# A change to a kernel

A Trainium2 kernel in Tile for eight cores. Each change is traced through the code before it is run; then its result is given, and at the end why.

## The inputs

From the reference program:

~~~python
D_MODEL = 2048
BATCH = 1
SEQ = 256
DEPTH = 1
CHUNK = 64
D_MIX = D_MODEL
D_LRU = D_MIX // 2
D_CONV = D_MIX - D_LRU
LRU_HEADS = 16
LRU_HEAD_DIM = D_LRU // LRU_HEADS
LRU_C = 8.0
LRU_CONV_W = 4
CONF_GROUPS = 16
CONF_CONV_W = 31
N_GROUPS = 4
EXPERTS_PER_GROUP = 8
TOP_K = 2
D_EXPERT = D_MODEL // 4
LN_EPS = 1e-5
DN_ALPHA = (2 * DEPTH) ** 0.25
DN_BETA = (8 * DEPTH) ** -0.25
kernel_name = "hymba_rglru_conformer_hiermoe_deepnorm"
_drawn_inputs = setup_float32
def setup_float32(seed: int = 0) -> dict:
    key = jax.random.key(0)
    ks = jax.random.split(key, 32)
    f32 = jnp.float32
    L = DEPTH
    G, E, F = N_GROUPS, EXPERTS_PER_GROUP, D_EXPERT
    def nrm(k, shape, scale):
        return jax.random.normal(k, shape, f32) * scale
    u = jax.random.uniform(ks[10], (L, D_LRU), f32, 0.9, 0.999)
    s = u ** (1.0 / LRU_C)
    return {
        "x": nrm(ks[0], (BATCH, SEQ, D_MODEL), 1.0),
        "ln_in_g": 1.0 + nrm(ks[1], (D_MODEL,), 0.02),
        "ln_in_b": nrm(ks[2], (D_MODEL,), 0.02),
        "w_in": nrm(ks[3], (L, D_MODEL, 2 * D_LRU + 2 * D_CONV), D_MODEL ** -0.5),
        "lru_conv_w": nrm(ks[4], (L, LRU_CONV_W, D_LRU), LRU_CONV_W ** -0.5),
        "lru_conv_b": nrm(ks[5], (L, D_LRU), 0.02),
        "lru_w_a": nrm(ks[6], (L, LRU_HEADS, LRU_HEAD_DIM, LRU_HEAD_DIM), LRU_HEAD_DIM ** -0.5),
        "lru_b_a": nrm(ks[7], (L, D_LRU), 0.02),
        "lru_w_x": nrm(ks[8], (L, LRU_HEADS, LRU_HEAD_DIM, LRU_HEAD_DIM), LRU_HEAD_DIM ** -0.5),
        "lru_b_x": nrm(ks[9], (L, D_LRU), 0.02),
        "lru_lambda": jnp.log(s) - jnp.log1p(-s),
        "conf_conv_w": nrm(ks[11], (L, CONF_CONV_W, D_CONV), CONF_CONV_W ** -0.5),
        "conf_conv_b": nrm(ks[12], (L, D_CONV), 0.02),
        "conf_ln_g": 1.0 + nrm(ks[13], (L, D_CONV), 0.02),
        "conf_ln_b": nrm(ks[14], (L, D_CONV), 0.02),
        "w_out": nrm(ks[15], (L, D_MIX, D_MODEL), D_MIX ** -0.5 * DN_BETA),
        "ln1_g": 1.0 + nrm(ks[16], (L, D_MODEL), 0.02),
        "ln1_b": nrm(ks[17], (L, D_MODEL), 0.02),
        "router_group_w": nrm(ks[18], (L, D_MODEL, G), D_MODEL ** -0.5),
        "router_group_b": nrm(ks[19], (L, G), 0.01),
        "router_expert_w": nrm(ks[20], (L, D_MODEL, G * E), D_MODEL ** -0.5),
        "router_expert_b": nrm(ks[21], (L, G * E), 0.01),
        "exp_w_gate": nrm(ks[22], (L, G, E, D_MODEL, F), D_MODEL ** -0.5),
        "exp_w_up": nrm(ks[23], (L, G, E, D_MODEL, F), D_MODEL ** -0.5),
        "exp_w_down": nrm(ks[24], (L, G, E, F, D_MODEL), F ** -0.5 * DN_BETA),
        "ln2_g": 1.0 + nrm(ks[25], (L, D_MODEL), 0.02),
        "ln2_b": nrm(ks[26], (L, D_MODEL), 0.02),
    }
def setup_float32(seed=0):
    import zlib
    import numpy as np
    out = dict(_drawn_inputs(seed))
    spreads = {}
    factors = {'lru_b_a': 64.0,
     'lru_b_x': 64.0,
     'conf_conv_b': 4.98,
     'conf_ln_g': 7.349,
     'conf_ln_b': 20.042,
     'router_group_b': 21.624,
     'router_expert_b': 24.625,
     'ln2_g': 20.393,
     'ln2_b': 21.606,
     'lru_conv_b': 3.896}
    for name, (base, spread) in spreads.items():
        noise = np.random.default_rng([zlib.crc32(name.encode()), seed]).standard_normal(out[name].shape)
        drawn = base * np.exp(spread * noise) if base else spread * noise
        out[name] = __import__('jax').numpy.asarray(drawn.astype(out[name].dtype))
    for name, factor in factors.items():
        out[name] = (out[name] * factor).astype(out[name].dtype)
    return out
def setup_inputs():
    return {k: jnp.asarray(v).astype(jnp.bfloat16) for k, v in setup_float32(0).items()}
~~~

## The kernel

This version passes the check below.

~~~python
from contextlib import ExitStack
from concourse import mybir, bass
import concourse.tile as tile
BF = mybir.dt.bfloat16
F32 = mybir.dt.float32
ALU = mybir.AluOpType
ACT = mybir.ActivationFunctionType
AX = mybir.AxisListType
G8 = [list(range(8))]
ALL = ("core_a", "core_b", "hbm")
ALPHA = 2.0 ** 0.25
EPS = 1e-5
C = 96
NG = 4 * C // 128
BIG = 1e30
WINDOW = 4
def input_shard_spec():
    ch = (None, ALL)
    ch3 = (None, None, ALL)
    ex = (None, ("core_a", "core_b"), "hbm", None, None)
    return {
        "lru_conv_w": ch3,
        "lru_conv_b": ch,
        "lru_w_a": (None, ALL, None, None),
        "lru_b_a": ch,
        "lru_w_x": (None, ALL, None, None),
        "lru_b_x": ch,
        "lru_lambda": ch,
        "conf_conv_w": ch3,
        "conf_conv_b": ch,
        "conf_ln_g": ch,
        "conf_ln_b": ch,
        "w_out": ch3,
        "exp_w_gate": ex,
        "exp_w_up": ex,
        "exp_w_down": ex,
    }
def kernel(tc, ins, outs):
    nc = tc.nc
    with ExitStack() as st:
        st.enter_context(nc.allow_low_precision(reason="bf16 operands, fp32 accumulation"))
        st.enter_context(tc.manual_schedule())
        body(tc, nc, ins, outs[0], st)
def body(tc, nc, ins, out, st):
    V, S, P, T, SP = nc.vector, nc.scalar, nc.gpsimd, nc.tensor, nc.sync
    pid = nc.partition_id()
    big = st.enter_context(tc.tile_pool(name="big", bufs=1))
    wts = st.enter_context(tc.tile_pool(name="wts", bufs=8))
    tmp = st.enter_context(tc.tile_pool(name="tmp", bufs=1))
    con = st.enter_context(tc.tile_pool(name="con", bufs=1))
    psp = st.enter_context(tc.tile_pool(name="psp", bufs=8, space=bass.MemoryType.PSUM))
    def ps(shape, dt=F32, name="ps"):
        return psp.tile(shape, dt, name=name, tag="ps")
    def ct(name, shape, dt=F32):
        return con.tile([128] + list(shape), dt, name=name)
    def send(cc, sem, dst, src, pat, kw="repeat"):
        inc = cc.remote_dma_broadcast_einops(dst, src, remote_sem=sem, **{kw: pat})
        cc.wait_inc(sem, inc, acquire=[dst])
    x = big.tile([128, 2, 2048], BF, name="x", tag="T1")
    xv = ins["x"][0].rearrange("(p t) d -> t p d", t=2)
    for t in range(2):
        for hh in range(2):
            SP.dma_start(out=x[:, t, 1024 * hh:1024 * hh + 1024], in_=xv[t, :, 1024 * hh:1024 * hh + 1024])
    win = wts.tile([128, 16, 4, 128], BF, name="win", tag="w")
    w_in = ins["w_in"][0].rearrange("(k p) (j c) -> p k j c", p=128, j=4)
    for k in range(16):
        SP.dma_start(out=win[:, k], in_=w_in[:, k, :, bass.ds(pid * 128, 128)])
    prA = con.tile([32, 128], BF, name="prA")
    prB = con.tile([74, 128], BF, name="prB")
    offB = {}
    nB = 0
    def rowsB(key, ap, n, eng):
        nonlocal nB
        eng.dma_start(out=prB[nB:nB + n, :], in_=ap)
        offB[key] = nB
        nB += n
    S.dma_start(out=prA[0:16, :], in_=ins["ln_in_g"][:].rearrange("(k p) -> k p", p=128))
    S.dma_start(out=prA[16:32, :], in_=ins["ln_in_b"][:].rearrange("(k p) -> k p", p=128))
    rowsB("ccw", ins["conf_conv_w"][0], 31, S)
    rowsB("lcw", ins["lru_conv_w"][0], 4, S)
    rowsB("lcb", ins["lru_conv_b"][:], 1, S)
    rowsB("lba", ins["lru_b_a"][:], 1, S)
    rowsB("lbx", ins["lru_b_x"][:], 1, S)
    rowsB("lam", ins["lru_lambda"][:], 1, S)
    onesf = ct("onesf", [128])
    V.memset(onesf[:], 1.0)
    onesb = ct("onesb", [128], BF)
    V.memset(onesb[:], 1.0)
    epsc = ct("epsc", [2])
    V.memset(epsc[:, 0:1], EPS)
    V.memset(epsc[:, 1:2], 1e-30)
    neghalf = ct("neghalf", [2])
    V.memset(neghalf[:], -0.5)
    ones8 = con.tile([8, 128], F32, name="ones8")
    V.memset(ones8[:], 1.0 / 1024)
    dum = ct("dum", [4])
    S.activation(dum[:, 0:1], epsc[:, 0:1], ACT.Abs_reciprocal_sqrt)
    identf = ct("identf", [128])
    ident = ct("ident", [128], BF)
    P.affine_select(out=ident[:], in_=onesb[:], pattern=[[-1, 128]], compare_op=ALU.is_equal, fill=0.0, base=0, channel_multiplier=1)
    wbd = ct("wbd", [2, 128], BF)
    P.memset(wbd[:], 0.0)
    rowsB("ccb", ins["conf_conv_b"][:], 1, P)
    rowsB("clg", ins["conf_ln_g"][:], 1, P)
    rowsB("clb", ins["conf_ln_b"][:], 1, P)
    rowsB("l1g", ins["ln1_g"][0].rearrange("(k p) -> k p", p=128), 16, P)
    rowsB("l1b", ins["ln1_b"][0].rearrange("(k p) -> k p", p=128), 16, P)
    for m, key in enumerate(("lru_w_a", "lru_w_x")):
        for h in range(2):
            P.dma_start(out=wbd[64 * h:64 * h + 64, m, 64 * h:64 * h + 64], in_=ins[key][0, h])
    P.affine_select(out=identf[:], in_=onesf[:], pattern=[[-1, 128]], compare_op=ALU.is_equal, fill=0.0, base=0, channel_multiplier=1)
    ustr = ct("ustr", [128], BF)
    P.affine_select(out=ustr[:], in_=onesb[:], pattern=[[1, 128]], compare_op=ALU.is_gt, fill=0.0, base=0, channel_multiplier=-1)
    iota1 = ct("iota1", [C], BF)
    P.iota(iota1[:], pattern=[[1, C]], base=1, channel_multiplier=0, allow_small_or_imprecise_dtypes=True)
    desc = ct("desc", [2, 4])
    for g in range(4):
        P.memset(desc[:, :, g], 4.0 - g)
    own = ct("own", [2, 32], BF)
    P.memset(own[:], 0.0)
    selt = ct("selt", [2, 32], BF)
    P.memset(selt[:], 0.0)
    early = wts.tile([128, 16384 // 4], F32, name="early", tag="w")
    eoff = {}
    enext = [0]
    def ev(tag, n, dt=F32):
        words = n if dt == F32 else (n + 1) // 2
        if tag not in eoff:
            eoff[tag] = enext[0]
            enext[0] += words
        a = early[:, eoff[tag]:eoff[tag] + words]
        return a if dt == F32 else a.bitcast(dt)
    xo = ev("xo", 512, BF).rearrange("p (t d) -> p t d", t=2)
    for t in range(2):
        SP.dma_start(out=xo[:, t], in_=xv[t, :, bass.ds(pid * 256, 256)])
    lgo = ev("lgo", 512, BF).rearrange("p (t d) -> p t d", t=2)
    for m, key in enumerate(("ln_in_g", "ln_in_b")):
        SP.dma_start(out=lgo[:, m], in_=ins[key][bass.ds(pid * 256, 256)].unsqueeze(0).to_broadcast([128, 256]))
    wout = con.tile([128, 16, 256], BF, name="wout", tag="T5")
    for q in range(4):
        SP.dma_start(out=wout[:, 4 * q:4 * q + 4], in_=ins["w_out"][0].rearrange("(k p) c -> p k c", p=128)[:, 4 * q:4 * q + 4])
    gwg = tmp.tile([128, 16, 4], BF, name="gwg")
    SP.dma_start(out=gwg[:], in_=ins["router_group_w"][0].rearrange("(p k) g -> p k g", p=128))
    gwe = ev("gwe", 512, BF).rearrange("p (k g) -> p k g", k=16)
    SP.dma_start(out=gwe, in_=ins["router_expert_w"][0].rearrange("(p k) g -> p k g", p=128))
    gb16 = tmp.tile([128, 2, 16], BF, name="gb16")
    SP.dma_start(out=gb16[:, 0], in_=ins["ln1_g"][0].rearrange("(p k) -> p k", p=128))
    SP.dma_start(out=gb16[:, 1], in_=ins["ln1_b"][0].rearrange("(p k) -> p k", p=128))
    rbias = tmp.tile([128, 36], BF, name="rbias")
    SP.dma_start(out=rbias[:, 0:4], in_=ins["router_group_b"][:].to_broadcast([128, 4]))
    SP.dma_start(out=rbias[:, 4:36], in_=ins["router_expert_b"][:].to_broadcast([128, 32]))
    rwo = tmp.tile([128, 2, 36], BF, name="rwo")
    SP.dma_start(out=rwo[:, :, 0:4], in_=ins["router_group_w"][0, bass.ds(pid * 256, 256), :].rearrange("(k p) g -> p k g", p=128))
    SP.dma_start(out=rwo[:, :, 4:36], in_=ins["router_expert_w"][0, bass.ds(pid * 256, 256), :].rearrange("(k p) g -> p k g", p=128))
    pieces = []
    def bulk(o, i):
        d = SP.dma_start(out=o, in_=i)
        if len(pieces) >= WINDOW:
            tc.add_manual_dep(d.ins, pieces[-WINDOW].ins.name, mybir.DependencyInfo(mybir.DependencyClass.Sync, mybir.DependencyReason.DATA), reason="bound the bytes ahead of an exchange")
        pieces.append(d)
    wg, wu = [], []
    for e in range(4):
        for key, lst in (("exp_w_gate", wg), ("exp_w_up", wu)):
            w = wts.tile([128, 16, 512], BF, name=f"{key}{e}", tag="w")
            for q in range(8):
                bulk(w[:, 2 * q:2 * q + 2], ins[key][0, 0, e].rearrange("(k p) f -> p k f", p=128)[:, 2 * q:2 * q + 2])
            lst.append(w)
    xn = big.tile([128, 2, 2048], BF, name="xn", tag="T4")
    mv = ct("mv", [2, 2])
    rs_in = ct("rs_in", [2])
    bns = [tmp.tile([128, 4, 6], F32, name=f"bns{t}") for t in range(2)]
    for c in range(4):
        V.bn_stats(out=bns[0][:, c], in_=x[:, 0, 512 * c:512 * c + 512])
    V.bn_aggr(out=mv[:, 0], in_=bns[0][:].rearrange("p a b -> p (a b)"))
    hs = ct("hs", [6])
    S.activation(xn[:, 1, 0:1024], x[:, 1, 0:1024], ACT.Identity, scale=1.0 / 2048, accum_out=hs[:, 0:1])
    S.activation(rs_in[:, 0:1], mv[:, 0, 1:2], ACT.Abs_reciprocal_sqrt, bias=epsc[:, 0:1])
    S.activation(xn[:, 1, 0:1024], x[:, 1, 0:1024], ACT.Square, scale=2048.0 ** -0.5, accum_out=hs[:, 1:2])
    for c in range(2):
        V.bn_stats(out=bns[1][:, c], in_=x[:, 1, 1024 + 512 * c:1536 + 512 * c])
    V.bn_aggr(out=hs[:, 2:4], in_=bns[1][:, 0:2].rearrange("p a b -> p (a b)"))
    V.tensor_scalar(out=xn[:, 0], in0=x[:, 0], scalar1=mv[:, 0, 0:1], scalar2=rs_in[:, 0:1], op0=ALU.subtract, op1=ALU.mult)
    V.scalar_tensor_tensor(out=mv[:, 1, 0:1], in0=hs[:, 2:3], scalar=0.5, in1=hs[:, 0:1], op0=ALU.mult, op1=ALU.add)
    V.scalar_tensor_tensor(out=hs[:, 4:5], in0=hs[:, 2:3], scalar=hs[:, 2:3], in1=hs[:, 3:4], op0=ALU.mult, op1=ALU.add)
    V.scalar_tensor_tensor(out=hs[:, 4:5], in0=hs[:, 4:5], scalar=0.5, in1=hs[:, 1:2], op0=ALU.mult, op1=ALU.add)
    V.scalar_tensor_tensor(out=hs[:, 5:6], in0=mv[:, 1, 0:1], scalar=mv[:, 1, 0:1], in1=hs[:, 4:5], op0=ALU.mult, op1=ALU.subtract)
    S.activation(rs_in[:, 1:2], hs[:, 5:6], ACT.Abs_reciprocal_sqrt, scale=-1.0, bias=epsc[:, 0:1])
    V.tensor_scalar(out=xn[:, 1], in0=x[:, 1], scalar1=mv[:, 1, 0:1], scalar2=rs_in[:, 1:2], op0=ALU.subtract, op1=ALU.mult)
    pTA = ct("pTA", [32])
    pTB = ct("pTB", [106])
    ptA = ps([128, 32], BF, name="ptA")
    T.transpose(ptA[:], prA[:], ident[0:32, 0:32])
    V.tensor_copy(pTA[:], ptA[:])
    hT = big.tile([128, 16, 256], BF, name="hT", tag="T3")
    hTp = hT[:].rearrange("p k (b t) -> p k t b", t=2)
    def tok(ap, t):
        return ap[:, t::2]
    for kk in range(8):
        tp = ps([128, 2, 256], BF, name="tp")
        for k2 in range(2):
            for t in range(2):
                k = 2 * kk + k2
                T.transpose(tp[:, k2, 128 * t:128 * t + 128], xn[:, t, 128 * k:128 * k + 128], ident[:])
        V.tensor_scalar(out=hTp[:, 2 * kk], in0=tp[:, 0].rearrange("p (t b) -> p t b", t=2), scalar1=pTA[:, 2 * kk:2 * kk + 1], scalar2=pTA[:, 16 + 2 * kk:17 + 2 * kk], op0=ALU.mult, op1=ALU.add)
        S.activation(hTp[:, 2 * kk + 1], tp[:, 1].rearrange("p (t b) -> p t b", t=2), ACT.Identity, bias=pTA[:, 17 + 2 * kk:18 + 2 * kk], scale=pTA[:, 2 * kk + 1:2 * kk + 2])
    ptB = ps([128, 74], BF, name="ptB")
    T.transpose(ptB[:], prB[:], ident[0:74, 0:74])
    V.tensor_copy(pTB[:, 0:74], ptB[:])
    def pc(key, k=0):
        return pTB[:, offB[key] + k:offB[key] + k + 1]
    sm = ct("sm", [8])
    lam = pc("lam")
    V.tensor_scalar(out=sm[:, 0:1], in0=lam, scalar1=-1.0, scalar2=0.0, op0=ALU.mult, op1=ALU.max)
    V.scalar_tensor_tensor(out=sm[:, 1:2], in0=sm[:, 0:1], scalar=2.0, in1=lam, op0=ALU.mult, op1=ALU.add)
    S.activation(sm[:, 2:3], sm[:, 1:2], ACT.Exp, scale=-1.0)
    S.activation(sm[:, 3:4], sm[:, 2:3], ACT.Ln, bias=1.0)
    S.activation(dum[:, 1:2], epsc[:, 0:1], ACT.Tanh)
    hb = ct("hb", [4])
    V.tensor_scalar(out=hb[:, 0:2], in0=pTB[:, offB["lba"]:offB["lba"] + 2], scalar1=0.5, scalar2=None, op0=ALU.mult)
    V.tensor_scalar(out=hb[:, 2:4], in0=pTB[:, offB["clg"]:offB["clg"] + 2], scalar1=0.5, scalar2=None, op0=ALU.mult)
    diag = big.tile([128, 35, 128], BF, name="diag", tag="T4")
    for j in (31, 32, 33, 34, *range(31)):
        V.tensor_scalar(out=diag[:, j], in0=ident[:], scalar1=pc("ccw", j), scalar2=None, op0=ALU.mult)
    V.tensor_tensor(out=sm[:, 4:5], in0=sm[:, 0:1], in1=sm[:, 3:4], op=ALU.add)
    V.tensor_scalar(out=sm[:, 5:6], in0=sm[:, 4:5], scalar1=4.0, scalar2=None, op0=ALU.mult)
    V.tensor_scalar(out=sm[:, 6:7], in0=sm[:, 4:5], scalar1=-4.0, scalar2=None, op0=ALU.mult)
    zl = ps([128, 2, 256], name="zl")
    zc = ps([128, 2, 256], name="zc")
    for k in range(16):
        for i, j in enumerate((3, 2, 0, 1)):
            z = (zl, zc)[j // 2]
            T.matmul(z[:, j % 2], lhsT=win[:, k, j], rhs=hT[:, k], start=(k == 0 and i % 2 == 0), stop=(k == 15), skip_group_check=True)
    sta = tmp.tile([8, 512], F32, name="sta")
    mixa = [big.tile([128, 8, 256], BF, name=f"mixa{h}", tag=f"M{h}") for h in range(2)]
    rcvL = ct("rcvL", [8, 76])
    rcvS = big.tile([128, 8, 2, 256], BF, name="rcvS", tag="T1")
    cA = tc.collective(replica_groups=G8, shared_outs=[sta[:], mixa[0][:], mixa[1][:], rcvL[:], rcvS[:]], sems=5)
    cc = cA.__enter__()
    def f1k(name, shape=(128, 256), dt=F32, tag=None):
        a = ev(tag or name, shape[1] if len(shape) == 2 else shape[1] * shape[2], dt)
        return a if len(shape) == 2 else a.rearrange("p (a b) -> p a b", a=shape[1])
    xpad = f1k("xpad", (128, 259), BF)
    V.memset(xpad[:, 0:3], 0.0)
    bpad = f1k("bpad", (128, 286), BF)
    V.memset(bpad[:, 0:30], 0.0)
    tg = f1k("tg", tag="fa")
    S.activation(tg[:], zc[:, 1], ACT.Tanh, scale=0.5)
    V.tensor_copy(xpad[:, 3:259], zl[:, 0])
    V.scalar_tensor_tensor(out=bpad[:, 30:286], in0=tg[:], scalar=1.0, in1=zc[:, 0], op0=ALU.add, op1=ALU.mult)
    pl = ps([128, 256], name="pl")
    for j in range(4):
        T.matmul(pl[:], lhsT=diag[:, 31 + j], rhs=xpad[:, j:j + 256], start=(j == 0), stop=(j == 3))
    pcv = ps([128, 256], name="pcv")
    for j in range(10):
        T.matmul(pcv[:], lhsT=diag[:, j], rhs=bpad[:, j:j + 256], start=(j == 0), stop=False)
    gsq = f1k("gsq", tag="ff")
    S.activation(gsq[:], zl[:, 1], ACT.Square)
    aib = f1k("aib", dt=BF)
    S.activation(aib[:], pl[:], ACT.Identity, bias=pc("lcb"))
    pg = ps([128, 2, 256], name="pg")
    for m in range(2):
        T.matmul(pg[:, m], lhsT=wbd[:, m], rhs=aib[:], start=(m == 0), stop=(m == 1), skip_group_check=True)
    for j in range(10, 31):
        T.matmul(pcv[:], lhsT=diag[:, j], rhs=bpad[:, j:j + 256], start=False, stop=(j == 30))
    ai = f1k("ai", tag="fc")
    V.tensor_scalar(out=ai[:], in0=pl[:], scalar1=pc("lcb"), scalar2=None, op0=ALU.add)
    V.tensor_scalar(out=gsq[:], in0=gsq[:], scalar1=0.044715, scalar2=1.0, op0=ALU.mult, op1=ALU.add)
    V.tensor_tensor(out=gsq[:], in0=gsq[:], in1=zl[:, 1], op=ALU.mult)
    ho = tmp.tile([128, 2, 256], F32, name="ho")
    for t in range(2):
        V.tensor_scalar(out=ho[:, t], in0=xo[:, t], scalar1=mv[:, t, 0:1], scalar2=rs_in[:, t:t + 1], op0=ALU.subtract, op1=ALU.mult)
        V.scalar_tensor_tensor(out=ho[:, t], in0=ho[:, t], scalar=ALPHA, in1=lgo[:, 0], op0=ALU.mult, op1=ALU.mult)
        V.scalar_tensor_tensor(out=ho[:, t], in0=lgo[:, 1], scalar=ALPHA, in1=ho[:, t], op0=ALU.mult, op1=ALU.add)
    tr, ti = f1k("tr", tag="fa"), f1k("ti")
    S.activation(tr[:], pg[:, 0], ACT.Tanh, scale=0.5, bias=hb[:, 0:1])
    at, tt = f1k("at"), f1k("tt")
    S.activation(at[:], tr[:], ACT.Exp, scale=sm[:, 6:7], bias=sm[:, 6:7])
    S.activation(tt[:], tr[:], ACT.Tanh, scale=sm[:, 5:6], bias=sm[:, 5:6])
    S.activation(ti[:], pg[:, 1], ACT.Tanh, scale=0.5, bias=hb[:, 1:2])
    S.activation(gsq[:], gsq[:], ACT.Tanh, scale=0.7978845608028654)
    gl = f1k("gl")
    V.scalar_tensor_tensor(out=ai[:], in0=ti[:], scalar=1.0, in1=ai[:], op0=ALU.add, op1=ALU.mult)
    V.scalar_tensor_tensor(out=gl[:], in0=gsq[:], scalar=1.0, in1=zl[:, 1], op0=ALU.add, op1=ALU.mult)
    asq = f1k("asq", tag="ff2")
    V.tensor_tensor(out=asq[:], in0=at[:], in1=at[:], op=ALU.mult)
    V.scalar_tensor_tensor(out=tt[:], in0=asq[:], scalar=1.0, in1=tt[:], op0=ALU.add, op1=ALU.mult)
    bc = f1k("bc", (128, 2, 256))
    bcs = f1k("bcs", (128, 2, 256), BF)
    S.activation(bcs[:, 0], pcv[:], ACT.Identity, scale=0.5, bias=pc("ccb"))
    S.activation(bcs[:, 1], pcv[:], ACT.Square, scale=0.5, bias=pc("ccb"))
    V.tensor_scalar(out=bc[:, 0], in0=pcv[:], scalar1=0.5, scalar2=pc("ccb"), op0=ALU.mult, op1=ALU.add)
    pst = ps([1, 512], name="pst")
    T.matmul(pst[:], lhsT=onesb[:, 0:1], rhs=bcs[:].rearrange("p a b -> p (a b)"), start=True, stop=True)
    stl = tmp.tile([1, 512], F32, name="stl")
    V.tensor_copy(stl[:, 0:256], pst[:, 0:256])
    S.copy(stl[:, 256:512], pst[:, 256:512])
    send(cc, cc.sems[0], sta[:], stl[:], "R p f -> S (R p) f")
    pmT = ps([128, 2, 256], name="pmT")
    for k in range(2):
        for t in range(2):
            T.matmul(tok(pmT[:, k], t), lhsT=ho[:, t, 128 * k:128 * k + 128], rhs=identf[:], start=(k == 0 and t == 0), stop=False, skip_group_check=True)
    rq = f1k("rq", tag="fa")
    S.activation(rq[:], tt[:], ACT.Abs_reciprocal_sqrt, bias=epsc[:, 1:2])
    V.tensor_tensor(out=ai[:], in0=ai[:], in1=tt[:], op=ALU.mult)
    V.tensor_tensor(out=ai[:], in0=ai[:], in1=rq[:], op=ALU.mult)
    hl = f1k("hl", tag="ff")
    V.tensor_tensor_scan(out=hl[:], data0=at[:], data1=ai[:], initial=0.0, op0=ALU.mult, op1=ALU.add)
    mixl = tmp.tile([128, 2, 256], BF, name="mixl")
    V.scalar_tensor_tensor(out=mixl[:, 0], in0=hl[:], scalar=0.25, in1=gl[:], op0=ALU.mult, op1=ALU.mult)
    send(cc, cc.sems[1], mixa[0][:], mixl[:, 0], "R p f -> S p R f")
    pbs = ps([128, 2, 256], name="pbs")
    T.matmul(pbs[:].rearrange("p a b -> p (a b)"), lhsT=ones8[:], rhs=sta[:], start=True, stop=True)
    msq = f1k("msq", tag="ff2")
    S.activation(msq[:], pbs[:, 0], ACT.Square)
    V.scalar_tensor_tensor(out=msq[:], in0=msq[:], scalar=-1.0, in1=pbs[:, 1], op0=ALU.mult, op1=ALU.add)
    V.tensor_scalar(out=msq[:], in0=msq[:], scalar1=0.0, scalar2=None, op0=ALU.max)
    S.activation(msq[:], msq[:], ACT.Abs_reciprocal_sqrt, bias=epsc[:, 0:1])
    S.activation(dum[:, 2:3], epsc[:, 0:1], ACT.Tanh)
    V.tensor_tensor(out=bc[:, 0], in0=bc[:, 0], in1=pbs[:, 0], op=ALU.subtract)
    V.tensor_tensor(out=bc[:, 0], in0=bc[:, 0], in1=msq[:], op=ALU.mult)
    S.activation(bc[:, 1], bc[:, 0], ACT.Tanh, scale=hb[:, 2:3], bias=hb[:, 3:4])
    V.tensor_scalar(out=bc[:, 0], in0=bc[:, 0], scalar1=hb[:, 2:3], scalar2=hb[:, 3:4], op0=ALU.mult, op1=ALU.add)
    V.scalar_tensor_tensor(out=mixl[:, 1], in0=bc[:, 1], scalar=1.0, in1=bc[:, 0], op0=ALU.add, op1=ALU.mult)
    send(cc, cc.sems[2], mixa[1][:], mixl[:, 1], "R p f -> S p R f")
    gown = ct("gown", [2])
    V.tensor_copy(gown[:], pTB[:, bass.ds(pid * 2 + offB["l1g"], 2)])
    rwg, rwf = ct("rwg", [2, 73], BF), ct("rwf", [2, 36])
    V.memset(rwg[:, :, 36:37], 1.0)
    for k in range(2):
        V.tensor_scalar(out=rwf[:, k], in0=rwo[:, k], scalar1=gown[:, k:k + 1], scalar2=None, op0=ALU.mult)
    V.tensor_copy(rwg[:, :, 0:36], rwf[:])
    V.tensor_tensor(out=rwg[:, :, 37:73], in0=rwf[:], in1=rwg[:, :, 0:36], op=ALU.subtract)
    pk = ps([128, 2, 36], name="pk")
    first = True
    for m in range(2):
        for k in range(16):
            lhsT = gb16[:, m, k:k + 1].to_broadcast([128, 128])
            T.matmul(pk[:, m, 0:4], lhsT=lhsT, rhs=gwg[:, k], start=first, stop=(k == 15), skip_group_check=True)
            T.matmul(pk[:, m, 4:36], lhsT=lhsT, rhs=gwe[:, k], start=False, stop=(k == 15), skip_group_check=True)
            first = False
    cgb = ct("cgb", [2, 36])
    V.tensor_copy(cgb[:, 0], pk[:, 0])
    V.tensor_tensor(out=cgb[:, 1], in0=pk[:, 1], in1=rbias[:], op=ALU.add)
    for r in range(8):
        for k in range(2):
            T.matmul(pmT[:, k], lhsT=wout[:, r, 128 * k:128 * k + 128], rhs=mixa[0][:, r], start=False, stop=False, skip_group_check=True)
    pm = ps([128, 2, 256], name="pm")
    for r in range(8):
        for t in range(2):
            T.matmul(pm[:, t], lhsT=tok(mixa[0][:, r], t), rhs=wout[:, r], start=(r == 0 and t == 0), stop=False, skip_group_check=True)
    shi, slo, sqT = (tmp.tile([128, 2, 256], BF, name=nm_) for nm_ in ("shi", "slo", "sqT"))
    def pm1(r):
        for t in range(2):
            T.matmul(pm[:, t], lhsT=tok(mixa[1][:, r], t), rhs=wout[:, 8 + r], start=False, stop=(r == 7), skip_group_check=True)
    for k in range(2):
        for r in range(8):
            T.matmul(pmT[:, k], lhsT=wout[:, 8 + r, 128 * k:128 * k + 128], rhs=mixa[1][:, r], start=False, stop=(r == 7), skip_group_check=True)
        S.copy(shi[:, k], pmT[:, k])
        S.activation(sqT[:, k], pmT[:, k], ACT.Square)
        V.tensor_tensor(out=slo[:, k], in0=pmT[:, k], in1=shi[:, k], op=ALU.subtract)
    for r in range(4):
        pm1(r)
    pL = ps([128, 2, 74], name="pL")
    for k in range(2):
        for t in range(2):
            T.matmul(pL[:, t, 0:73], lhsT=tok(shi[:, k], t), rhs=rwg[:, k], start=(t == 0 and k == 0), stop=False, skip_group_check=True)
            T.matmul(pL[:, t, 73:74], lhsT=tok(sqT[:, k], t), rhs=onesb[:, 0:1], start=False, stop=(k == 1), skip_group_check=True)
            T.matmul(pL[:, t, 0:37], lhsT=tok(slo[:, k], t), rhs=rwg[:, k, 0:37], start=False, stop=(k == 1), skip_group_check=True)
    sndf = ct("sndf", [2, 38])
    V.tensor_copy(sndf[:, :, 36:38], pL[:, :, 36:74:37])
    llo = ct("llo", [2, 36])
    V.tensor_copy(llo[:], pL[:, :, 37:73])
    V.tensor_tensor(out=sndf[:, :, 0:36], in0=pL[:, :, 0:36], in1=llo[:], op=ALU.add)
    send(cc, cc.sems[3], rcvL[:], sndf[:].rearrange("p t f -> p (t f)"), "R p f -> S p R f")
    for r in range(4, 8):
        pm1(r)
    sb = tmp.tile([128, 2, 256], BF, name="sb")
    V.tensor_tensor(out=sb[:], in0=pm[:], in1=ho[:], op=ALU.add)
    send(cc, cc.sems[4], rcvS[:], sb[:], "R p t f -> S p R t f")
    cA.__exit__(None, None, None)
    S.activation(dum[:, 3:4], epsc[:, 0:1], ACT.Exp)
    L = ct("L", [2, 38])
    V.tensor_reduce(out=L[:].rearrange("p a b -> p (a b)"), in_=rcvL[:].rearrange("p r f -> p f r"), axis=AX.X, op=ALU.add)
    mu, ms, rs, nm = ct("mu", [2]), ct("ms", [2]), ct("rs", [2]), ct("nm", [2])
    V.tensor_scalar(out=mu[:], in0=L[:, :, 36], scalar1=1.0 / 2048, scalar2=None, op0=ALU.mult)
    V.tensor_tensor(out=ms[:], in0=mu[:], in1=mu[:], op=ALU.mult)
    V.scalar_tensor_tensor(out=rs[:], in0=L[:, :, 37], scalar=1.0 / 2048, in1=ms[:], op0=ALU.mult, op1=ALU.subtract)
    V.tensor_scalar(out=rs[:], in0=rs[:], scalar1=0.0, scalar2=EPS, op0=ALU.max, op1=ALU.add)
    P.tensor_tensor(out=rs[:], in0=rs[:], in1=neghalf[:], op=ALU.pow)
    V.tensor_scalar(out=mu[:], in0=mu[:], scalar1=-1.0, scalar2=None, op0=ALU.mult)
    lgt = ct("lgt", [2, 36])
    for t in range(2):
        V.scalar_tensor_tensor(out=lgt[:, t], in0=cgb[:, 0], scalar=mu[:, t:t + 1], in1=L[:, t, 0:36], op0=ALU.mult, op1=ALU.add)
    for t in range(2):
        V.scalar_tensor_tensor(out=lgt[:, t], in0=lgt[:, t], scalar=rs[:, t:t + 1], in1=cgb[:, 1], op0=ALU.mult, op1=ALU.add)
    V.tensor_tensor(out=nm[:], in0=mu[:], in1=rs[:], op=ALU.mult)
    gm = ct("gm", [2])
    V.tensor_reduce(out=gm[:], in_=lgt[:, :, 0:4], axis=AX.X, op=ALU.max)
    gmb = gm[:].unsqueeze(2).to_broadcast([128, 2, 4])
    ge, gd, gq, gm2 = ct("ge", [2, 4]), ct("gd", [2, 4]), ct("gq", [2, 4]), ct("gm2", [2])
    V.tensor_tensor(out=gq[:], in0=lgt[:, :, 0:4], in1=gmb, op=ALU.is_equal)
    V.tensor_tensor(out=gq[:], in0=gq[:], in1=desc[:], op=ALU.mult)
    V.tensor_reduce(out=gm2[:], in_=gq[:], axis=AX.X, op=ALU.max)
    V.tensor_tensor(out=gq[:], in0=gq[:], in1=gm2[:].unsqueeze(2).to_broadcast([128, 2, 4]), op=ALU.is_equal)
    V.tensor_scalar(out=gq[:], in0=gq[:], scalar1=-1.0, scalar2=BIG, op0=ALU.add, op1=ALU.mult)
    v = ct("v", [2, 32])
    V.tensor_tensor(out=v[:].rearrange("p t (g e) -> p t g e", g=4), in0=lgt[:, :, 4:36].rearrange("p t (g e) -> p t g e", g=4),
                    in1=gq[:].unsqueeze(3).to_broadcast([128, 2, 4, 8]), op=ALU.add)
    top, mr = ct("top", [2, 8]), ct("mr", [2, 32])
    for t in range(2):
        V.max(out=top[:, t], in_=v[:, t])
    m1, d21, e21 = ct("m1", [2]), ct("d21", [2]), ct("e21", [2])
    V.tensor_copy(m1[:], top[:, :, 0])
    V.tensor_tensor(out=d21[:], in0=top[:, :, 1], in1=top[:, :, 0], op=ALU.subtract)
    V.memset(top[:, :, 2:8], 3e38)
    for t in range(2):
        V.match_replace(out=mr[:, t], in_to_replace=top[:, t], in_values=v[:, t], imm_value=2e38)
    mro, vo, io = ct("mro", [2, 4]), ct("vo", [2, 4]), ct("io", [2, 4], BF)
    V.tensor_copy(vo[:], v[:, :, bass.ds(pid * 4, 4)])
    V.tensor_copy(mro[:], mr[:, :, bass.ds(pid * 4, 4)])
    V.tensor_tensor(out=io[:], in0=mro[:], in1=vo[:], op=ALU.not_equal)
    pp = ps([128, 2, 4], name="pp")
    T.matmul(pp[:, 0], lhsT=ustr[:], rhs=io[:, 0], start=True, stop=True)
    T.matmul(pp[:, 1], lhsT=onesb[:], rhs=io[:, 0], start=True, stop=False)
    T.matmul(pp[:, 1], lhsT=ustr[:], rhs=io[:, 1], start=False, stop=True)
    n = big.tile([128, 2, 8, 256], BF, name="n", tag="T3")
    S.activation(n[:, 0], rcvS[:, :, 0], ACT.Identity, scale=rs[:, 0:1], bias=nm[:, 0:1])
    P.tensor_scalar(out=n[:, 1], in0=rcvS[:, :, 1], scalar1=rs[:, 1:2], scalar2=nm[:, 1:2], op0=ALU.mult, op1=ALU.add)
    po = ct("po", [2, 4], BF)
    V.scalar_tensor_tensor(out=po[:], in0=pp[:], scalar=1.0, in1=io[:], op0=ALU.add, op1=ALU.mult)
    Sg = tmp.tile([128, 2, 4, C], BF, name="Sg", tag="stl")
    for t in range(2):
        V.tensor_tensor(out=Sg[:, t], in0=iota1[:].unsqueeze(1).to_broadcast([128, 4, C]),
                        in1=po[:, t].unsqueeze(2).to_broadcast([128, 4, C]), op=ALU.is_equal)
    V.tensor_tensor(out=gd[:], in0=lgt[:, :, 0:4], in1=gmb, op=ALU.subtract)
    V.tensor_tensor(out=vo[:], in0=vo[:], in1=m1[:].unsqueeze(2).to_broadcast([128, 2, 4]), op=ALU.subtract)
    S.activation(ge[:], gd[:], ACT.Exp)
    S.activation(e21[:], d21[:], ACT.Exp)
    S.activation(vo[:], vo[:], ACT.Exp)
    gs = ct("gs", [2])
    V.tensor_reduce(out=gs[:], in_=ge[:], axis=AX.X, op=ALU.add)
    V.scalar_tensor_tensor(out=gs[:], in0=e21[:], scalar=1.0, in1=gs[:], op0=ALU.add, op1=ALU.mult)
    V.reciprocal(gs[:], gs[:])
    V.tensor_tensor(out=vo[:], in0=vo[:], in1=gs[:].unsqueeze(2).to_broadcast([128, 2, 4]), op=ALU.mult)
    V.tensor_tensor(out=vo[:], in0=vo[:], in1=io[:], op=ALU.mult)
    Sw = tmp.tile([128, 2, 4, C], BF, name="Sw", tag="ho")
    for t in range(2):
        P.tensor_tensor(out=Sw[:, t], in0=Sg[:, t], in1=vo[:, t].unsqueeze(2).to_broadcast([128, 4, C]), op=ALU.mult)
    S.activation(dum[:, 0:1], epsc[:, 0:1], ACT.Silu)
    yrs = [big.tile([128, 2, 2, 512], BF, name=f"yrs{h}", tag=f"M{h}") for h in range(2)]
    fina = big.tile([128, 2, 8, 256], BF, name="fina", tag="T1")
    cB = tc.collective(replica_groups=G8, shared_outs=[yrs[0][:], yrs[1][:], fina[:]], sems=6)
    cc = cB.__enter__()
    XT = big.tile([128, 16, 4 * C], BF, name="XT", tag="T4")
    nf = n[:].rearrange("p t r d -> p t (r d)")
    for k in range(16):
        px = ps([128, 4 * C], name="px")
        for t in range(2):
            T.matmul(px[:], lhsT=nf[:, t, 128 * k:128 * k + 128], rhs=Sg[:, t].rearrange("p e c -> p (e c)"), start=(t == 0), stop=(t == 1))
        if k % 2 == 0:
            V.tensor_scalar(out=XT[:, k], in0=px[:], scalar1=pc("l1g", k), scalar2=pc("l1b", k), op0=ALU.mult, op1=ALU.add)
        else:
            S.activation(XT[:, k], px[:], ACT.Identity, bias=pc("l1b", k), scale=pc("l1g", k))
    t5 = con.tile([128, 4096], BF, name="t5", tag="T5")
    lnb = t5[:, 0:2048].rearrange("p (m f) -> p m f", m=4)
    for m, key in enumerate(("ln1_g", "ln1_b", "ln2_g", "ln2_b")):
        for q in range(4):
            SP.dma_start(out=lnb[32 * q:32 * q + 32, m], in_=ins[key][:, 512 * q:512 * q + 512].to_broadcast([32, 512]))
    wd = []
    for q in range(4):
        w = wts.tile([128, 4, 4, 512], BF, name=f"wd{q}", tag="w")
        for e in range(4):
            for f2 in range(2):
                bulk(w[:, e, 2 * f2:2 * f2 + 2], ins["exp_w_down"][0, 0, e, :, 512 * q:512 * q + 512].rearrange("(k p) d -> p k d", p=128)[:, 2 * f2:2 * f2 + 2])
        wd.append(w)
    for t in range(2):
        V.tensor_copy(own[:, t, t::2], ident[:, bass.ds(pid * 16, 16)])
        V.tensor_reduce(out=selt[:, t, t::2], in_=ident[:].rearrange("p (r a) -> p a r", r=8), axis=AX.X, op=ALU.add)
    tokm = ct("tokm", [4, 32])
    V.tensor_reduce(out=tokm[:, 0], in_=identf[:].rearrange("p (q a) -> p a q", q=4), axis=AX.X, op=ALU.add)
    V.tensor_scalar(out=tokm[:, 0], in0=tokm[:, 0], scalar1=1.0 / 2048, scalar2=None, op0=ALU.mult)
    for q in range(1, 4):
        V.tensor_copy(tokm[:, q], tokm[:, 0])
    Pm = tmp.tile([128, NG, 256], BF, name="Pm")
    aT = ct("aT", [4, 4, C], BF)
    for e in range(4):
        pga = ps([128, 4, C], name="pga")
        pup = ps([128, 4, C], name="pup")
        for w, p in ((wg[e], pga), (wu[e], pup)):
            for f in range(4):
                for k in range(16):
                    T.matmul(p[:, f], lhsT=w[:, k, 128 * f:128 * f + 128], rhs=XT[:, k, C * e:C * e + C], start=(k == 0), stop=(k == 15))
        sg = tmp.tile([128, 4, C], BF, name="sg", tag=("fa", "fc")[e % 2])
        S.activation(sg[:], pga[:], ACT.Silu)
        V.tensor_tensor(out=aT[:, :, e], in0=sg[:], in1=pup[:], op=ALU.mult)
        if e == 0:
            for g in range(NG):
                pt = ps([128, 256], BF, name="pt")
                for t in range(2):
                    T.transpose(pt[:, 128 * t:128 * t + 128], Sw[:, t].rearrange("p e c -> p (e c)")[:, 128 * g:128 * g + 128], ident[:])
                V.tensor_copy(Pm[:, g], pt[:])
            prz = ps([128, 512], name="prz")
            for q in range(4):
                for t in range(2):
                    T.matmul(prz[32 * q:32 * q + 32], lhsT=own[:, t], rhs=nf[:, t, 512 * q:512 * q + 512], start=(t == 0), stop=(t == 1))
        if e == 1:
            res = t5[:, 2048:3072].bitcast(F32)
            V.scalar_tensor_tensor(out=res, in0=prz[:], scalar=ALPHA, in1=lnb[:, 0], op0=ALU.mult, op1=ALU.mult)
            V.scalar_tensor_tensor(out=res, in0=lnb[:, 1], scalar=ALPHA, in1=res, op0=ALU.mult, op1=ALU.add)
    S.activation(dum[:, 1:2], epsc[:, 0:1], ACT.Abs_reciprocal_sqrt)
    aTf = aT[:].rearrange("p f e c -> p f (e c)")
    late = wts.tile([128, 8192], BF, name="late", tag="w")
    psum2 = ps([128, 512], name="psum2")
    T.matmul(psum2[:], lhsT=identf[:], rhs=res, start=True, stop=False, skip_group_check=True)
    def sel(q):
        for t in range(2):
            T.matmul(psum2[32 * q:32 * q + 32], lhsT=selt[:, t], rhs=yrs[q // 2][:, q % 2, t], start=False, stop=(t == 1), skip_group_check=True)
    for q in range(4):
        yev = late[:, 2048 * (q % 2):2048 * (q % 2) + 512 * NG].rearrange("p (e f) -> p e f", e=NG)
        for g in range(NG):
            py = ps([128, 512], name="py")
            for f in range(4):
                for j in range(4):
                    s0 = 128 * g + 32 * j
                    T.matmul(py[32 * j:32 * j + 32], lhsT=aTf[:, f, s0:s0 + 32], rhs=wd[q][:, s0 // C, f], start=(f == 0), stop=(f == 3))
            if g % 2 == 0:
                V.tensor_copy(yev[:, g], py[:])
            else:
                S.copy(yev[:, g], py[:])
        yp = late[:, 4096 + 1024 * q:4096 + 1024 * q + 1024].rearrange("p (t f) -> p t f", t=2)
        for t in range(2):
            pc2 = ps([128, 512], name="pc2")
            for g in range(NG):
                T.matmul(pc2[:], lhsT=Pm[:, g, 128 * t:128 * t + 128], rhs=yev[:, g], start=(g == 0), stop=(g == NG - 1))
            if t == 0:
                V.tensor_copy(yp[:, t], pc2[:])
            else:
                S.copy(yp[:, t], pc2[:])
        send(cc, cc.sems[q], yrs[q // 2][:, q % 2], yp, "R (S a) t f -> S (R a) t f", "rearrange")
        if q > 0:
            sel(q - 1)
    sel(3)
    s2 = tmp.tile([128, 512], F32, name="s2")
    sq2 = tmp.tile([128, 512], BF, name="sq2", tag="shi")
    st2, m2 = ct("st2", [2]), ct("m2", [4])
    V.tensor_reduce(out=st2[:, 0:1], in_=psum2[:], axis=AX.X, op=ALU.add)
    S.activation(sq2[:], psum2[:], ACT.Square, accum_out=st2[:, 1:2])
    pst2 = ps([128, 2], name="pst2")
    T.matmul(pst2[:], lhsT=tokm[:].rearrange("p q a -> p (q a)"), rhs=st2[:], start=True, stop=True)
    V.tensor_copy(m2[:, 0:2], pst2[:])
    V.scalar_tensor_tensor(out=m2[:, 2:3], in0=m2[:, 0:1], scalar=m2[:, 0:1], in1=m2[:, 1:2], op0=ALU.mult, op1=ALU.subtract)
    S.activation(m2[:, 3:4], m2[:, 2:3], ACT.Abs_reciprocal_sqrt, scale=-1.0, bias=epsc[:, 0:1])
    V.scalar_tensor_tensor(out=s2[:], in0=psum2[:], scalar=m2[:, 0:1], in1=lnb[:, 2], op0=ALU.subtract, op1=ALU.mult)
    fin = tmp.tile([128, 2, 256], BF, name="fin")
    for h in range(2):
        V.scalar_tensor_tensor(out=fin[:, h], in0=s2[:, 256 * h:256 * h + 256], scalar=m2[:, 3:4], in1=lnb[:, 3, 256 * h:256 * h + 256], op0=ALU.mult, op1=ALU.add)
        send(cc, cc.sems[4 + h], fina[:, h], fin[:, h], "R p f -> S p R f")
    cB.__exit__(None, None, None)
    o = out[0].rearrange("(r a) (q h f) -> q h a r f", r=8, q=4, h=2)
    for h in range(2):
        for q in range(4):
            eng = SP if q % 2 == 0 else S
            eng.dma_start(out=o[q, h], in_=fina[32 * q:32 * q + 32, h])
~~~

## The check

Each version is built for the chip and then run in the instruction-level simulator with its race detector on. The run must end, and the outputs must be finite and agree with the reference within bounds. A version can fail by a data race, a semaphore race, a deadlock, NaN or inf, wrong values, a read of memory that it has not written, or a refusal by the build. The simulator fills memory that was never written with NaN and refuses most reads of bytes that still belong to an earlier tile. Tile gives a tile its slot at its first write; tiles of one tag take their slots in the order in which the code first writes them, while other ready work may be reordered; a deadlock over slots is found when the kernel is built. The race detector takes semaphore waits and drains, with what follows from them, as order. Queue order serves between TensorE's matmuls and transposes, except in the row-tile case below; on another engine it does not order a compute instruction's write after an earlier compute instruction's read, whatever the distance. It also counts as data races, when nothing orders them, two engines on one PSUM bank and 32-partition quadrant, reads included; two matmuls from different row tiles of one tiling mode into one bank and quadrant; and two Pool instructions in which different Q7 cores both read or both write the same 16 partitions, the cores being counted from each operand's start partition. A wait on an engine's compute instruction covers its earlier compute instructions. Most reads of SBUF or PSUM bytes last written under another tensor's name are refused, padding included.

## Change 1, to the kernel above

~~~diff
--- before.py
+++ after.py
@@ -10,7 +10,8 @@
 ALL = ("core_a", "core_b", "hbm")
 ALPHA = 2.0 ** 0.25
 EPS = 1e-5
-C = 96
+C = 64
+TAILS = ((64, 64), (128, 128))
 NG = 4 * C // 128
 BIG = 1e30
 WINDOW = 4
@@ -111,8 +112,8 @@
     P.affine_select(out=identf[:], in_=onesf[:], pattern=[[-1, 128]], compare_op=ALU.is_equal, fill=0.0, base=0, channel_multiplier=1)
     ustr = ct("ustr", [128], BF)
     P.affine_select(out=ustr[:], in_=onesb[:], pattern=[[1, 128]], compare_op=ALU.is_gt, fill=0.0, base=0, channel_multiplier=-1)
-    iota1 = ct("iota1", [C], BF)
-    P.iota(iota1[:], pattern=[[1, C]], base=1, channel_multiplier=0, allow_small_or_imprecise_dtypes=True)
+    iota1 = ct("iota1", [256], BF)
+    P.iota(iota1[:], pattern=[[1, 256]], base=1, channel_multiplier=0, allow_small_or_imprecise_dtypes=True)
     desc = ct("desc", [2, 4])
     for g in range(4):
         P.memset(desc[:, :, g], 4.0 - g)
@@ -152,6 +153,9 @@
     rwo = tmp.tile([128, 2, 36], BF, name="rwo")
     SP.dma_start(out=rwo[:, :, 0:4], in_=ins["router_group_w"][0, bass.ds(pid * 256, 256), :].rearrange("(k p) g -> p k g", p=128))
     SP.dma_start(out=rwo[:, :, 4:36], in_=ins["router_expert_w"][0, bass.ds(pid * 256, 256), :].rearrange("(k p) g -> p k g", p=128))
+    lnb = ct("lnb", [4, 512], BF)
+    for m, key in enumerate(("ln1_g", "ln1_b", "ln2_g", "ln2_b")):
+        SP.dma_start(out=lnb[:, m], in_=ins[key][0].rearrange("(q f) -> q f", q=4).unsqueeze(1).to_broadcast([4, 32, 512]))
     pieces = []
     def bulk(o, i):
         d = SP.dma_start(out=o, in_=i)
@@ -423,6 +427,9 @@
     T.matmul(pp[:, 0], lhsT=ustr[:], rhs=io[:, 0], start=True, stop=True)
     T.matmul(pp[:, 1], lhsT=onesb[:], rhs=io[:, 0], start=True, stop=False)
     T.matmul(pp[:, 1], lhsT=ustr[:], rhs=io[:, 1], start=False, stop=True)
+    pn = ps([128, 4], name="pn")
+    for t in range(2):
+        T.matmul(pn[:], lhsT=onesb[:], rhs=io[:, t], start=(t == 0), stop=(t == 1))
     n = big.tile([128, 2, 8, 256], BF, name="n", tag="T3")
     S.activation(n[:, 0], rcvS[:, :, 0], ACT.Identity, scale=rs[:, 0:1], bias=nm[:, 0:1])
     P.tensor_scalar(out=n[:, 1], in0=rcvS[:, :, 1], scalar1=rs[:, 1:2], scalar2=nm[:, 1:2], op0=ALU.mult, op1=ALU.add)
@@ -430,8 +437,11 @@
     V.scalar_tensor_tensor(out=po[:], in0=pp[:], scalar=1.0, in1=io[:], op0=ALU.add, op1=ALU.mult)
     Sg = tmp.tile([128, 2, 4, C], BF, name="Sg", tag="stl")
     for t in range(2):
-        V.tensor_tensor(out=Sg[:, t], in0=iota1[:].unsqueeze(1).to_broadcast([128, 4, C]),
+        V.tensor_tensor(out=Sg[:, t], in0=iota1[:, 0:C].unsqueeze(1).to_broadcast([128, 4, C]),
                         in1=po[:, t].unsqueeze(2).to_broadcast([128, 4, C]), op=ALU.is_equal)
+    cnt = ct("cnt", [5], mybir.dt.int32)
+    V.tensor_copy(cnt[:, 0:4], pn[:])
+    V.tensor_reduce(out=cnt[:, 4:5], in_=pn[:], axis=AX.X, op=ALU.max)
     V.tensor_tensor(out=gd[:], in0=lgt[:, :, 0:4], in1=gmb, op=ALU.subtract)
     V.tensor_tensor(out=vo[:], in0=vo[:], in1=m1[:].unsqueeze(2).to_broadcast([128, 2, 4]), op=ALU.subtract)
     S.activation(ge[:], gd[:], ACT.Exp)
@@ -461,11 +471,6 @@
             V.tensor_scalar(out=XT[:, k], in0=px[:], scalar1=pc("l1g", k), scalar2=pc("l1b", k), op0=ALU.mult, op1=ALU.add)
         else:
             S.activation(XT[:, k], px[:], ACT.Identity, bias=pc("l1b", k), scale=pc("l1g", k))
-    t5 = con.tile([128, 4096], BF, name="t5", tag="T5")
-    lnb = t5[:, 0:2048].rearrange("p (m f) -> p m f", m=4)
-    for m, key in enumerate(("ln1_g", "ln1_b", "ln2_g", "ln2_b")):
-        for q in range(4):
-            SP.dma_start(out=lnb[32 * q:32 * q + 32, m], in_=ins[key][:, 512 * q:512 * q + 512].to_broadcast([32, 512]))
     wd = []
     for q in range(4):
         w = wts.tile([128, 4, 4, 512], BF, name=f"wd{q}", tag="w")
@@ -482,17 +487,61 @@
     for q in range(1, 4):
         V.tensor_copy(tokm[:, q], tokm[:, 0])
     Pm = tmp.tile([128, NG, 256], BF, name="Pm")
-    aT = ct("aT", [4, 4, C], BF)
-    for e in range(4):
-        pga = ps([128, 4, C], name="pga")
-        pup = ps([128, 4, C], name="pup")
+    engs = [mybir.EngineType.PE, mybir.EngineType.Activation, mybir.EngineType.DVE]
+    load = [nc.values_load(cnt[0:1, e:e + 1], engines=engs, min_val=0, max_val=256) for e in range(5)]
+    aTt = [[ct(f"aTt{e}{u}", [4, TAILS[u][1]], BF) for u in range(2)] for e in range(4)]
+    Pmt = [[con.tile([TAILS[u][1], 256], BF, name=f"Pmt{e}{u}") for u in range(2)] for e in range(4)]
+    def ffn(e, XTe, nn, dst):
+        pga = ps([128, 4, nn], name="pga")
+        pup = ps([128, 4, nn], name="pup")
         for w, p in ((wg[e], pga), (wu[e], pup)):
             for f in range(4):
                 for k in range(16):
-                    T.matmul(p[:, f], lhsT=w[:, k, 128 * f:128 * f + 128], rhs=XT[:, k, C * e:C * e + C], start=(k == 0), stop=(k == 15))
-        sg = tmp.tile([128, 4, C], BF, name="sg", tag=("fa", "fc")[e % 2])
+                    T.matmul(p[:, f], lhsT=w[:, k, 128 * f:128 * f + 128], rhs=XTe(k), start=(k == 0), stop=(k == 15))
+        sg = tmp.tile([128, 4, nn], BF, name="sg", tag="sg", bufs=2)
         S.activation(sg[:], pga[:], ACT.Silu)
-        V.tensor_tensor(out=aT[:, :, e], in0=sg[:], in1=pup[:], op=ALU.mult)
+        V.tensor_tensor(out=dst, in0=sg[:], in1=pup[:], op=ALU.mult)
+    def tail(e, u):
+        base, nn = TAILS[u]
+        St = tmp.tile([128, 2, nn], BF, name="St", tag="St")
+        Swt = tmp.tile([128, 2, nn], BF, name="Swt", tag="Swt")
+        for t in range(2):
+            V.tensor_tensor(out=St[:, t], in0=iota1[:, base:base + nn], in1=po[:, t, e:e + 1].to_broadcast([128, nn]), op=ALU.is_equal)
+            V.tensor_scalar(out=Swt[:, t], in0=St[:, t], scalar1=vo[:, t, e:e + 1], scalar2=None, op0=ALU.mult)
+        XTt = tmp.tile([128, 16, nn], BF, name="XTt", tag="XTt")
+        for k4 in range(4):
+            px = ps([128, 4, nn], name="pxt")
+            for kk in range(4):
+                k = 4 * k4 + kk
+                for t in range(2):
+                    T.matmul(px[:, kk], lhsT=nf[:, t, 128 * k:128 * k + 128], rhs=St[:, t], start=(t == 0), stop=(t == 1))
+            for kk in range(4):
+                k = 4 * k4 + kk
+                if kk % 2 == 0:
+                    V.tensor_scalar(out=XTt[:, k], in0=px[:, kk], scalar1=pc("l1g", k), scalar2=pc("l1b", k), op0=ALU.mult, op1=ALU.add)
+                else:
+                    S.activation(XTt[:, k], px[:, kk], ACT.Identity, bias=pc("l1b", k), scale=pc("l1g", k))
+        ffn(e, lambda k: XTt[:, k], nn, aTt[e][u][:])
+        pt = ps([nn, 256], BF, name="ptt")
+        for t in range(2):
+            T.transpose(pt[:, 128 * t:128 * t + 128], Swt[:, t], ident[:])
+        V.tensor_copy(Pmt[e][u][:], pt[:])
+    def down_tail(e, u, q, pcs):
+        nn = TAILS[u][1]
+        py = ps([nn, 512], name="pyt")
+        for f in range(4):
+            T.matmul(py[:], lhsT=aTt[e][u][:, f], rhs=wd[q][:, e, f], start=(f == 0), stop=(f == 3))
+        yt = tmp.tile([nn, 512], BF, name="yt", tag="yt")
+        V.tensor_copy(yt[:], py[:])
+        for t in range(2):
+            T.matmul(pcs[t][:], lhsT=Pmt[e][u][:, 128 * t:128 * t + 128], rhs=yt[:], start=False, stop=True, skip_group_check=True)
+    aT = ct("aT", [4, 4, C], BF)
+    for e in range(4):
+        ffn(e, lambda k: XT[:, k, C * e:C * e + C], C, aT[:, :, e])
+        with tc.If(load[e] > TAILS[0][0]):
+            tail(e, 0)
+            with tc.If(load[e] > TAILS[1][0]):
+                tail(e, 1)
         if e == 0:
             for g in range(NG):
                 pt = ps([128, 256], BF, name="pt")
@@ -504,14 +553,14 @@
                 for t in range(2):
                     T.matmul(prz[32 * q:32 * q + 32], lhsT=own[:, t], rhs=nf[:, t, 512 * q:512 * q + 512], start=(t == 0), stop=(t == 1))
         if e == 1:
-            res = t5[:, 2048:3072].bitcast(F32)
-            V.scalar_tensor_tensor(out=res, in0=prz[:], scalar=ALPHA, in1=lnb[:, 0], op0=ALU.mult, op1=ALU.mult)
-            V.scalar_tensor_tensor(out=res, in0=lnb[:, 1], scalar=ALPHA, in1=res, op0=ALU.mult, op1=ALU.add)
+            res = tmp.tile([128, 512], F32, name="res")
+            V.scalar_tensor_tensor(out=res[:], in0=prz[:], scalar=ALPHA, in1=lnb[:, 0], op0=ALU.mult, op1=ALU.mult)
+            V.scalar_tensor_tensor(out=res[:], in0=lnb[:, 1], scalar=ALPHA, in1=res[:], op0=ALU.mult, op1=ALU.add)
     S.activation(dum[:, 1:2], epsc[:, 0:1], ACT.Abs_reciprocal_sqrt)
     aTf = aT[:].rearrange("p f e c -> p f (e c)")
     late = wts.tile([128, 8192], BF, name="late", tag="w")
     psum2 = ps([128, 512], name="psum2")
-    T.matmul(psum2[:], lhsT=identf[:], rhs=res, start=True, stop=False, skip_group_check=True)
+    T.matmul(psum2[:], lhsT=identf[:], rhs=res[:], start=True, stop=False, skip_group_check=True)
     def sel(q):
         for t in range(2):
             T.matmul(psum2[32 * q:32 * q + 32], lhsT=selt[:, t], rhs=yrs[q // 2][:, q % 2, t], start=False, stop=(t == 1), skip_group_check=True)
@@ -528,14 +577,18 @@
             else:
                 S.copy(yev[:, g], py[:])
         yp = late[:, 4096 + 1024 * q:4096 + 1024 * q + 1024].rearrange("p (t f) -> p t f", t=2)
-        for t in range(2):
-            pc2 = ps([128, 512], name="pc2")
+        pcs = [ps([128, 512], name=f"pc{t}") for t in range(2)]
+        for t in range(2):
             for g in range(NG):
-                T.matmul(pc2[:], lhsT=Pm[:, g, 128 * t:128 * t + 128], rhs=yev[:, g], start=(g == 0), stop=(g == NG - 1))
-            if t == 0:
-                V.tensor_copy(yp[:, t], pc2[:])
-            else:
-                S.copy(yp[:, t], pc2[:])
+                T.matmul(pcs[t][:], lhsT=Pm[:, g, 128 * t:128 * t + 128], rhs=yev[:, g], start=(g == 0), stop=(g == NG - 1))
+        with tc.If(load[4] > TAILS[0][0]):
+            for e in range(4):
+                with tc.If(load[e] > TAILS[0][0]):
+                    down_tail(e, 0, q, pcs)
+                    with tc.If(load[e] > TAILS[1][0]):
+                        down_tail(e, 1, q, pcs)
+        V.tensor_copy(yp[:, 0], pcs[0][:])
+        S.copy(yp[:, 1], pcs[1][:])
         send(cc, cc.sems[q], yrs[q // 2][:, q % 2], yp, "R (S a) t f -> S (R a) t f", "rearrange")
         if q > 0:
             sel(q - 1)
~~~

### Trace

1. The diff, in order:
   - `C` goes from 96 to 64, so `NG` goes from 3 to 2. `TAILS` is new.
   - `iota1` widens to 256 columns.
   - `lnb` becomes its own `con` tile, loaded early by four broadcast DMAs on SP. The `t5` tile and its 16 DMAs go.
   - `pn` (PSUM) gets two matmuls, and `cnt` (int32) is written from it by two DVE instructions.
   - `values_load` reads five counts for PE, Activation and DVE.
   - `aTt` and `Pmt` are 16 new `con` tiles.
   - `ffn`, `tail` and `down_tail` are new, with `tmp` tags `sg` (2 slots), `St`, `Swt`, `XTt` and `yt`.
   - `res` becomes a `tmp` tile.
   - `pcs` holds two PSUM banks per q, with conditional accumulation before the two evacuations.

2. Routing arithmetic. Does every load from 0 to 256 have a place? The base covers positions 1 to 64, tail 0 tests `iota1[:, 64:128]` (65 to 128), and tail 1 tests `iota1[:, 128:256]` (129 to 256). The conditions are load > 64 and load > 128. bf16 holds integers to 256 exactly, and so does `po`. `pn` sums `io[:, 0]` and `io[:, 1]` over all 128 partitions, so each partition holds the full count per expert. `cnt[0:1, e]` is that count, and `cnt[:, 4]` the maximum. No token is lost.

3. Base layout with C = 64. `XT` column slices are 64e to 64e+63. `aTf` has 256 columns; with g = 0, j = 0..3, `s0` is 0, 32, 64, 96 and `s0 // C` is 0, 0, 1, 1; with g = 1 the experts are 2, 2, 3, 3. `Pm` has two 128-row groups. `yev` offsets are 2048·(q%2) with 1024 columns used. This agrees.

4. PSUM in `ffn` and `tail`. At nn = 128, `[128, 4, 128]` fp32 is 2048 bytes, one bank; `pxt` is the same. Each kk group is finished before the next `start=True`. The Trainium skill (PSUM) states that the first flag clears written bits and not data, so finished columns survive.

5. Conditional accumulation on `pcs`. Does the `start=False` matmul add or overwrite? For q = 0, t = 0, the g = 0 matmul starts over all 128 partitions and 512 columns, and g = 1 adds. Every bit is then set, so `down_tail` adds. The two evacuations follow the `If` and read the sum. `pcs[0]` and `pcs[1]` are separate banks. `pyt` needs a third and `psum2` a fourth, of eight. Nothing starves on that count, if only the banks live at once matter.

6. Who writes `aTt` and `Pmt` before they are read? `tail(e, 0)` runs under `load[e] > 64`, and `down_tail(e, 0, …)` under the same test inside `load[4] > 64`, which is implied by it. Tail 1 pairs likewise under 128. Written bytes are exactly the read bytes: `aTt` all four f, `Pmt` all nn rows. No unwritten read appears.

7. Operands. Pool gets no new PSUM access: `pn` is read by `V` only. `Swt` transposes give `[nn, 256]` bf16 into a bf16 PSUM tile, 512 bytes. `lnb[:, m]` is `[128, 512]` while its source is `[4, 32, 512]`; the element counts match (65,536) and the order is p = 32q + i, as the old slices had it. Whether the builder accepts the differing ranks is not shown.

8. Space, since the old code packs hard (`early`, shared tags `stl`, `ho`, `shi`). Bytes per partition before, small tiles rounded to 32:
   - `wts`: 8 × 16384 = 131072.
   - `big`: T1 8192, T3 8192, M0 and M1 4096 each, T4 = `XT` 16·384·2 = 12288. Sum 36864.
   - `tmp`: small 640; `sta`, `ho`, `stl` 6144; `mixl` 1024; `shi`, `slo`, `sqT` 3072; `sb` 1024; `Pm` 1536; `sg` two tags 1536; `s2` 2048; `fin` 1024. Sum 18048.
   - `con`: T5 8192, `aT` 3072, `rcvL` 2432, the rest about 8480. Sum about 22176.
   - Total about 208160, against about 208 KiB. It fits with some 4.7 KiB left.

9. The same after the change:
   - `wts`: 131072.
   - `big`: T4 is now set by `diag`, 35·128·2 = 8960, so the sum is 33536.
   - `tmp`: 18048 − 512 (`Pm`) + 512 (`sg`, 2 × 1024 sized by nn = 128) + `St` 512 + `Swt` 512 + `XTt` 4096 + `yt` 1024 + `res` 2048 = 26240.
   - `con`: 22176 + `iota1` 320 + `lnb` 4096 + `cnt` 32 + `aTt` 4·(512 + 1024) = 6144 + `Pmt` 8·512 = 4096 − `aT` 1024 = 35840. T5 stays at 8192 because `wout` is that size.
   - Total 226688, about 221.4 KiB.

10. Which limit holds? The Trainium skill (SBUF) gives 224 KiB active per partition on trn2 and about 208 KiB usable after the 16 KiB reserved for DMA descriptors. The kernel issues DMAs from Pool (`rowsB(..., P)`, the `wbd` loads), the path those rings serve. 226688 exceeds 212992 by 13696 bytes. Even with the whole 224 KiB (229376) only 2688 would remain.

11. Could slots be shared to shrink this? `aTt{e}{u}` and `Pmt{e}{u}` carry different names and so different tags; `lnb`, `res`, `XTt`, `St`, `Swt` and `yt` are each new tags in pools open for the whole body. A tag keeps its slot at its largest tile, and all four pools stay entered in `st`. Nothing printed lets one tag lie over another, so the conditional tiles cost their bytes even where no tail runs.

12. Weighing. The arithmetic, accumulation and conditional reads close. What remains is the byte total, which does not depend on schedule or data and is met when the pools are laid out, before anything runs. A second, smaller doubt is also a build matter: the rank of the `lnb` source. The forecast is a refusal for lack of SBUF space; it would be wrong only if the descriptor reserve is not taken from these pools.

Verdict before the run: the build refuses it (chance of passing: 22 in 100).

### Result

The version was refused by the build.

~~~text
ValueError: Not enough space for pool "con" with 35 kb per partition, max_allocated=0 in MemoryType.SB. There was 21.46875 kb per partition left
Pool allocated at kernel.py:59
~~~

## Why change 1 failed

Another version passed the same check. Against the failing version (the hunks that bear on the fault; 4 others are left out):

~~~diff
--- before.py
+++ after.py
@@ -46,7 +46,7 @@
     V, S, P, T, SP = nc.vector, nc.scalar, nc.gpsimd, nc.tensor, nc.sync
     pid = nc.partition_id()
     big = st.enter_context(tc.tile_pool(name="big", bufs=1))
-    wts = st.enter_context(tc.tile_pool(name="wts", bufs=8))
+    wts = st.enter_context(tc.tile_pool(name="wts", bufs=7))
     tmp = st.enter_context(tc.tile_pool(name="tmp", bufs=1))
     con = st.enter_context(tc.tile_pool(name="con", bufs=1))
     psp = st.enter_context(tc.tile_pool(name="psp", bufs=8, space=bass.MemoryType.PSUM))
~~~

The message names `con`: it wants 35 kb per partition and 21.46875 kb, 21984 bytes, are left. The pools before it take `wts` 8 × 16384 = 131072, `big` 33536 and `tmp` 26240 bytes, together 190848. The shortfall is 35840 − 21984 = 13856 bytes.

The change grew the pools. In `con`, `aTt` adds 6144, `Pmt` 4096, `lnb` 4096, the wider `iota1` 320 and `cnt` 32, while `aT` shrinks by 1024. In `tmp`, `XTt`, `res`, `yt`, `St` and `Swt` add 8192. `big` falls only by 3328, since `diag` now sets tag `T4`; dropping `t5` saves nothing, because `wout` holds `T5` at 8192. Tiles written only inside an `If` keep their slots all the same.

The deciding rule is the message's space check. The Trainium skill (SBUF) gives about 208 KiB usable, within 160 bytes of what the message implies (190848 + 21984 = 212832).

`bufs=7` on `wts` frees 16384 bytes, leaving 2528 spare by this count. It cures the shortage with real space, at the price of one weight slot fewer. The PSUM edits in the same repair change no SBUF total.

On a chip. The build refuses this version, so no program exists and nothing reaches a chip.

The trace in hindsight. The forecast was right. Steps 9 and 10 decided it: the trace's 35840 bytes for `con` is exactly the message's 35 kb.

One number is off. Step 10 says "226688 exceeds 212992 by 13696 bytes"; the message leaves 212832 for the four SBUF pools, so the excess is 13856. The 160 bytes between are not explained by the printed lines.

The result confirms step 10's reading that the reserve, or nearly that much, is withheld. The doubt about the `lnb` source in steps 7 and 12 is settled by the passing version, which keeps that DMA unchanged. Step 5's "Nothing starves on that count" was not tested: this version never ran, and the passing one allocates its tail banks outside the arms.

To carry over. When a change adds distinctly named tiles to pools that stay open for the whole kernel, even tiles used only in conditional arms, add every tag at its number of slots (`bufs`) times its largest tile in bytes against the roughly 208 KiB usable, and count a removed tile as a saving only if it alone was the largest of its tag.
